# A change to a kernel

A Trainium2 kernel in Tile. Each change is traced through the code before it is run; then its result is given, and at the end why.

## The inputs

From the reference program:

~~~python
D_MODEL = 1024
BATCH = 1
SEQ = 1024
DEPTH = 1
CHUNK = 64
HEAD_DIM = 64
M_HEADS = 4
R_HEADS = 6
W_HEADS = 6
M_WIDTH = M_HEADS * HEAD_DIM
R_WIDTH = R_HEADS * HEAD_DIM
W_WIDTH = W_HEADS * HEAD_DIM
MIX_WIDTH = M_WIDTH + R_WIDTH + W_WIDTH
CONV_WIDTH = 4
W_LORA = 64
A_LORA = 64
G_LORA = 128
D_FF = -(-8 * D_MODEL // (3 * 256)) * 256
M_COLS = 4 * M_WIDTH + 2 * M_HEADS
R_COLS = 4 * R_WIDTH
W_COLS = 3 * W_WIDTH + W_LORA + A_LORA + G_LORA
P_COLS = M_COLS + R_COLS + W_COLS
RMS_EPS = 1e-6
HEAD_LN_EPS = 1e-5
RWKV_LN_EPS = 64e-5
ROPE_BASE = 10000.0
M_INIT = -1e30
kernel_name = "hybrid_mlstm_retention_rwkv7_trunk"
_first_inputs = setup_inputs
_narrow_inputs = setup_inputs
~~~

The reference program's inputs, by name, type and shape:

~~~text
x: float32 [1, 1024, 1024]
w_in: float32 [1, 1024, 3976]
ln1_g: float32 [1, 1024]
ln2_g: float32 [1, 1024]
lnf_g: float32 [1024]
m_conv: float32 [1, 4, 512]
m_b_i: float32 [1, 4]
m_b_f: float32 [1, 4]
m_ln_g: float32 [1, 256]
rw_mu: float32 [1, 1408]
rw_w0: float32 [1, 384]
rw_w_up: float32 [1, 64, 384]
rw_a0: float32 [1, 384]
rw_a_up: float32 [1, 64, 384]
rw_g_up: float32 [1, 128, 384]
rw_k_k: float32 [1, 384]
rw_k_a: float32 [1, 384]
rw_r_k: float32 [1, 384]
rw_ln_g: float32 [1, 384]
rw_ln_b: float32 [1, 384]
w_out: float32 [1, 1024, 1024]
w_gate: float32 [1, 1024, 2816]
w_up: float32 [1, 1024, 2816]
w_down: float32 [1, 2816, 1024]
~~~

## The kernel

This version passes the check below. Parts that the changes do not touch are left out, as marked.

~~~python
import math
from contextlib import ExitStack
from itertools import islice
import numpy as np
import concourse.bass as bass
import concourse.tile as tile
from concourse import mybir
from concourse._compat import with_exitstack
F32 = mybir.dt.float32
F32R = mybir.dt.float32r
AF = mybir.ActivationFunctionType
ALU = mybir.AluOpType
AX = mybir.AxisListType
PSUM = bass.MemoryType.PSUM
DRAM = bass.MemoryType.DRAM
P = 128
T = 1024
D = 1024
HF = 512
KT = 8
DH = 64
NC64 = 16
D_FF = 2816
FT = D_FF // P
# ... lines 25 to 27 left out
VEC = {}
# ... lines 29 to 36 left out
CST = {}
# ... lines 38 to 46 left out
def trunk_kernel(ctx: ExitStack, tc: tile.TileContext, a: dict, out: bass.AP):
    nc = tc.nc
    V, S, G, PE, SY = nc.vector, nc.scalar, nc.gpsimd, nc.tensor, nc.sync
    const = ctx.enter_context(tc.tile_pool(name="const", bufs=1))
    act = ctx.enter_context(tc.tile_pool(name="act", bufs=4))
    dram = ctx.enter_context(tc.tile_pool(name="dram", bufs=1, space=DRAM))
    WRAW, WHL = 3, 4
# ... lines 54 to 58 left out
    def acc_tile():
        return ps_a.tile([P, HF], F32, name="acc", tag="acc")
    def misc_tile():
        return ps_m.tile([P, HF], F32, name="misc", tag="misc")
    def chain_tile():
        return ps_c.tile([P, HF], F32, name="chain", tag="chain")
    vec = const.tile([P, NVEC], F32, name="vec")
    SY.dma_start(out=vec, in_=a["vec"])
    def vc(name, i=0):
        lo = VEC[name][0] + i
        return vec[:, lo:lo + 1]
    def cc(name):
        lo, hi = CST[name]
        return cst[:, lo:hi]
    def split_hi(hi, src, scale=1.0):
        S.activation(hi, src, AF.Copy, scale=scale)
    def split_lo(lo, src, hi, eng=None):
        (eng or V).tensor_tensor(lo, src, hi.bitcast(F32), ALU.subtract)
    def w_tile(k, n, name, dtype, bufs):
        return wp.tile([P, 528], dtype, name=name, tag=name, bufs=bufs)[:, 0:k * n].rearrange("p (k c) -> p k c", k=k)
    def w_part(src):
        raw = w_tile(*src.shape[1:], "wraw", F32, WRAW)
        SY.dma_start(out=raw, in_=src)
        return raw
    def w_split(raw, eng=None):
        hi, lo = (w_tile(*raw.shape[1:], n, F32R, WHL) for n in ("whi", "wlo"))
        split_hi(hi, raw)
        split_lo(lo, raw, hi, eng)
        return [(hi[:, j, :], lo[:, j, :]) for j in range(hi.shape[1])]
    def split_parts(parts, eng=None):
        return [w for p in parts for w in w_split(p, eng)]
    def load_w(src, eng=None):
        return split_parts([w_part(src[:, k:k + 4]) for k in (0, 4)], eng)
    def three(ps, w, xh, xl, ks=range(KT)):
        for k in ks:
            hi, lo = w[k]
            PE.matmul(ps, lhsT=hi, rhs=xh[:, k, :], start=(k == 0), stop=False)
            PE.matmul(ps, lhsT=hi, rhs=xl[:, k, :], start=False, stop=False)
            PE.matmul(ps, lhsT=lo, rhs=xh[:, k, :], start=False, stop=(k == KT - 1))
    clock, events = [0.0], {}
    def signal(name, after=0.0):
        events[name] = clock[0] + after
    def weave(gens, sharing):
        live = [[0.0, None, g] for g in gens + sharing]
        holder = None
        while live:
            ready = [math.inf if (holder and s is not holder and s[2] in sharing) else
# ... lines 106 to 120 left out
    QUARTERS = (range(0, 2), range(2, 4), range(4, 6), range(6, 8))
    PART = 6 * 0.214
    def rms_stats(pool, acc, ntt, tag, dst):
        ps = misc_tile()
        for t in range(ntt):
            for j, s in enumerate(acc):
                PE.matmul(ps[:, t:t + 1], lhsT=s[:, t * P:(t + 1) * P], rhs=ones1, start=(j == 0), stop=(j == len(acc) - 1))
        ms = pool.tile([P, KT], F32, name="ms", tag=f"ms{tag}")
        V.tensor_scalar(ms[:, :ntt], ps[:, :ntt], 1.0 / D, RMS_EPS, ALU.mult, ALU.add)
        G.tensor_tensor(dst[:, :ntt], ms[:, :ntt], neghalf[:, :ntt], ALU.pow)
    def rms_expand(ps, rstd, t0, n):
        for t in range(n):
            PE.matmul(ps[:, t * P:(t + 1) * P], lhsT=rstd[:, t0 + t:t0 + t + 1].broadcast_to([P, P]),
                      rhs=ident, start=True, stop=True)
    two = (0, 1)
# ... lines 136 to 148 left out
    big = ctx.enter_context(tc.tile_pool(name="big", bufs=2))
    ph1 = ctx.enter_context(ExitStack())
    sb = ph1.enter_context(tc.tile_pool(name="sb", bufs=1, reuse_waits="tile"))
    at = ph1.enter_context(tc.tile_pool(name="at", bufs=1, reuse_waits="tile"))
# ... lines 153 to 164 left out
    def etmp(n=HF, name="e"):
        return ev.tile([P, 516], F32, name=name, tag="ev")[:, 0:n]
    xh, xl = zip(*([act.tile([P, KT, HF], F32R, name="act", tag="act") for _ in two] for _ in two))
    raw = [big.tile([P, KT, HF], F32, name="x_raw", tag="E") for _ in two]
    cst = const.tile([P, NCST], F32, name="cst")
    def load_x(h, k, n=2):
        SY.dma_start(out=raw[h][:, k:k + n], in_=a["xT"][:, k:k + n, h * HF:(h + 1) * HF])
# ... lines 172 to 174 left out
    first = [[w_part(a["w_cm"][0][:, 0:4])]]
# ... lines 176 to 180 left out
    SY.dma_start(out=cst, in_=a["cst"])
    first += [w_cm(2), [sb.tile([P, KT, P], F32, name="first_w", tag="kb")]]
    SY.dma_start(out=first[2][0], in_=a["w_cm"][5])
# ... lines 184 to 201 left out
    SY.dma_start(out=up, in_=a["wa_up"])
    sums = [[tmp(name="sqa") for _ in two] for _ in two]
    def split_x(h, k):
        xt, hi = raw[h][:, k, :], xh[h][:, k, :]
        S.activation(hi, xt, AF.Copy, scale=vc("ln1_g", k))
        V.scalar_tensor_tensor(xl[h][:, k, :], in0=xt, scalar=vc("ln1_g", k), in1=hi.bitcast(F32),
                               op0=ALU.mult, op1=ALU.subtract)
    def square_x(h, k):
        xt, acc = raw[h][:, k, :], sums[h][k % 2]
        sq = tmp(name="sq") if k > 1 else acc
# ... lines 212 to 226 left out
    def scale_x():
# ... lines 228 to 230 left out
        ps = misc_tile()
        rms_expand(ps, rstd, 4 * h, 4)
        S.copy(out=RS[:, h * HF:(h + 1) * HF], in_=ps)
# ... lines 234 to 242 left out
    first[0] = first[0][0] + first[0][1]
    first[1] = split_parts(first[1])
# ... lines 245 to 248 left out
    first[2] = [(w_hi[:, k, :], w_lo[:, k, :]) for k in range(KT)]
    def proj(*tiles, ws=None, between=iter(())):
        ws = ws or [load_w(a["w_cm"][idx], V) for idx, _ in tiles]
        for h in range(2):
            for (idx, done), w in zip(tiles, ws):
                ps = acc_tile()
# ... lines 255 to 287 left out
    def rwkv_proj():
        rp = lambda: tmp((P, HF + 1), "rp")
        tiles = [shift_mix(0, rp, lambda: sb.tile([P, HF], F32, name="wa", tag="wa", bufs=2), take_wa)]
        for i in range(3):
            if i:
                yield f"taken{i - 1}"
            for n, j in (("r", 2), ("k", 5), ("v", 8)):
                def take(h, m, n=n, i=i):
                    rkv[n, i, h] = m
                    if n == "v":
                        signal(f"rkv{i}{h}", 1.5)
# ... lines 299 to 314 left out
    def rwkv_half(i, h, r, k, v):
        ch = slice(i * P, (i + 1) * P)
        pa = misc_tile()
        PE.matmul(pa, lhsT=up[64:128, ch], rhs=wa[h][64:128, :], start=True, stop=True)
        th = tmp(name="th")
        S.activation(th, pa, AF.Tanh, scale=0.5, bias=ha0[:, i:i + 1])
        kk = tmp(name="kk")
        S.activation(kk, k, AF.Copy, scale=vc("k_k", i))
# ... lines 323 to 331 left out
        S.activation(t1, th, AF.Identity, scale=hka[:, i:i + 1], bias=oka[:, i:i + 1])
        V.tensor_tensor(k, k, t1, ALU.mult)
        V.scalar_tensor_tensor(t1, in0=r, scalar=vc("r_k", i), in1=k, op0=ALU.mult, op1=ALU.mult)
        pb = misc_tile()
        PE.matmul(pb, lhsT=cc("bones"), rhs=t1, start=True, stop=True)
        V.tensor_tensor(t1, pb, v, ALU.mult)
        S.activation(t1, t1, AF.Identity, bias=vc("ln_b", i))
        SY.dma_start(out=add_dram[h][i], in_=t1)
        X = sb.tile([P, 8, 2, 64], F32, name="X", tag="X", bufs=2)
# ... lines 341 to 344 left out
        S.copy(out=X[64:128, 1::2, 0, :], in_=p4[64:128, :, 0, :])
        S.copy(out=X[0:64, 0::2, 1, :], in_=p4[0:64, :, 1, :])
        S.copy(out=X[64:128, 0::2, 0, :], in_=p4[0:64, :, 0, :])
        S.copy(out=X[0:64, 1::2, 1, :], in_=p4[64:128, :, 1, :])
        pw = misc_tile()
        PE.matmul(pw, lhsT=up[0:64, ch], rhs=wa[h][0:64, :], start=True, stop=True)
        cs = tmp(name="cs")
        S.activation(cs, pw, AF.Tanh, scale=0.5, bias=hw0[:, i:i + 1])
# ... lines 353 to 359 left out
        S.activation(ek, cs, AF.Exp, scale=EDEC)
# ... lines 361 to 372 left out
        E = big.tile([P, 8, 2, 256], F32, name="E", tag="E")
# ... lines 374 to 420 left out
    def rwkv_inverse():
        for i in range(3):
            for h in range(2):
                yield f"ab{i}{h}"
                E, ab_d = hv_E[i, h]
# ... lines 426 to 474 left out
    def rwkv_chain_pair(i):
        st = None
        for h in range(2):
            yield f"inv{i}{h}"
            yield f"prep{i}{h}"
            E, X, dl = (hv[i, h][n] for n in ("E", "X", "dl"))
            for c in range(8):
# ... lines 482 to 488 left out
                first, last = h == 0 and c == 0, h == 1 and c == 7
                if first:
                    st = sb.tile([P, 64], F32, name="st", tag="st", bufs=2)
# ... lines 492 to 512 left out
                    nst = sb.tile([P, 64], F32, name="st", tag="st", bufs=2)
# ... lines 514 to 525 left out
                if not last:
                    st = nst
# ... lines 528 to 534 left out
    def rwkv_out():
        yield "gate"
        for i in range(3):
            for h in range(2):
                yield f"prep{i}{h}"
                for b in range(2):
# ... lines 541 to 543 left out
                    add, ga = gate(), gate()
                    SY.dma_start(out=add, in_=add_dram[h][i][:, sl])
                    SY.dma_start(out=ga, in_=gate_dram[h][3 + i][:, sl])
                    G.tensor_tensor(add, add, ga, ALU.mult)
# ... lines 548 to 553 left out
                    pt = misc_tile()[:, 0:256]
# ... lines 555 to 560 left out
                    V.tensor_tensor(gl, gl, add, ALU.add)
                    if i < 2:
                        SY.dma_start(out=yw_dram[h][i][:, sl], in_=gl)
                    else:
                        yh, yl = yT[h]
                        split_hi(yh[:, 7, sl], gl)
                        split_lo(yl[:, 7, sl], gl, yh[:, 7, sl])
                    yield 0.9, 0.0
    def rwkv_gate():
        gup = a_tile("gup")
        SY.dma_start(out=gup, in_=a["g_up"])
        def take(h, s):
            S.activation(s, s, AF.Tanh, scale=0.5)
            V.tensor_scalar(s, s, 0.5, 0.5, ALU.mult, ALU.add)
            for i in range(3):
                pg = misc_tile()
                PE.matmul(pg, lhsT=gup[:, i * P:(i + 1) * P], rhs=s, start=True, stop=True)
                for w in range(2):
                    g = etmp(name="g")
                    S.activation(g, pg, AF.Copy, scale=1.0 if w else vc("ln_g", i))
                    SY.dma_start(out=gate_dram[h][3 * w + i], in_=g)
        yield from proj(shift_mix(1, lambda: etmp(HF + 1, "gp"), lambda: etmp(name="sgl"), take))
        signal("gate", 5.0)
        yield 5.0, 0.0
    def mlstm_proj(j):
        carry = sb.tile([P, 3], F32, name="carry3", tag="carry3", bufs=2)
        def conv(h, ps):
            p = etmp(HF + 3, "mp")
            if h == 0:
                G.memset(p[:, 0:3], 0.0)
            else:
                G.tensor_copy(p[:, 0:3], carry)
            evict(ps, h, p[:, 3:HF + 3])
            if h == 0:
                G.tensor_copy(carry, p[:, HF:HF + 3])
            cv = etmp(name="cv")
            S.activation(cv, p[:, 3:HF + 3], AF.Copy, scale=vc("conv", 4 * j + 3))
            for w in range(3):
                V.scalar_tensor_tensor(cv, in0=p[:, w:w + HF], scalar=vc("conv", 4 * j + w), in1=cv,
                                       op0=ALU.mult, op1=ALU.add)
            th = etmp(name="mth")
            S.activation(th, cv, AF.Tanh, scale=0.5)
            V.tensor_scalar(th, th, 0.5, 0.5, ALU.mult, ALU.add)
# ... lines 604 to 606 left out
    def tok_proj(g, ts=range(KT)):
        n = 264 if g == 0 else 256
        vh = {0: (0, 4), 5: (0, 4), 6: (0, 2)}.get(g)
        gc = {1: slice(0, 256), 6: slice(128, 256), 7: slice(0, 256)}.get(g)
        nv = vh[1] if vh else 0
        w = []
        for part in [w_part(a[f"w_tm{g}"][:, k:k + 2]) for k in range(0, KT, 2)]:
            if nv:
                heads = part[:, :, 0:64 * nv].rearrange("p k (h d) -> p k h d", d=64)
                mean = sb.tile([P, 2, nv], F32, name="wmean", tag="wmean", bufs=2)
                V.tensor_reduce(mean, heads, AX.X, ALU.add)
                V.tensor_scalar(mean, mean, 1.0 / 64, None, ALU.mult)
                G.tensor_tensor(heads, heads, mean.unsqueeze(3).broadcast_to([P, 2, nv, 64]), ALU.subtract)
            w += w_split(part, V)
        for t in ts:
            ps = acc_tile()
            o = ps[:, 0:n]
# ... lines 624 to 630 left out
            vt = etmp(256, "vt")
            if g == 0:
                S.activation(vt, o[:, 0:256], AF.Copy, scale=rstd[:, t:t + 1])
                S.activation(GT[:, :, t, :], o[:, 256:264].rearrange("p (w h) -> p w h", h=4), AF.Copy, scale=rstd[:, t:t + 1])
            elif g in (2, 3, 4):
                v4, o4 = (z.rearrange("p (h x d) -> p h x d", x=2, d=32) for z in (vt, o))
                cs = rot[:, t, :].rearrange("p (w x d) -> p w x d", w=2, x=2)
                b4 = etmp(256, "vb").rearrange("p (h x d) -> p h x d", x=2, d=32)
# ... lines 639 to 644 left out
                G.tensor_tensor(v4, v4, b4, ALU.add)
            elif vh:
# ... lines 647 to 650 left out
            if gc:
                S.activation(vt[:, gc], o[:, gc], AF.Tanh, scale=rhalf[:, t:t + 1])
                G.tensor_scalar(vt[:, gc], vt[:, gc], 0.5, 0.5, ALU.mult, ALU.add)
# ... lines 654 to 660 left out
    def a_tile(name, n=384, parts=P):
        return at.tile([P, 384], F32, name=name, tag="a", bufs=11)[0:parts, 0:n]
    rot = at.tile([P, KT, P], F32, name="rot", tag="rot")
    SY.dma_start(out=rot, in_=a["rot"])
    def mlstm_gates():
        lanes = [a_tile("gl", parts=32).rearrange("p (n t) -> p n t", n=3) for _ in two]
        ones, gi, gf, t0, t1, gg = (lanes[n // 3][:, n % 3] for n in range(6))
        G.memset(ones, 1.0)
        pt = misc_tile()
        for w in range(2):
            PE.transpose(out=pt[0:32, w * P:(w + 1) * P], in_=GT[:, w].rearrange("p c h -> p (c h)"), identity=ident)
        V.tensor_scalar(gi, pt[0:32, 0:P], vc("b_i")[0:32], None, ALU.add)
        V.tensor_scalar(gf, pt[0:32, P:2 * P], vc("b_f")[0:32], None, ALU.add)
        V.scalar_tensor_tensor(t0, in0=gf, scalar=-1.0, in1=gf, op0=ALU.mult, op1=ALU.min)
        S.activation(t0, t0, AF.Exp)
        S.activation(t0, t0, AF.Ln, bias=1.0)
        V.scalar_tensor_tensor(t0, in0=gf, scalar=0.0, in1=t0, op0=ALU.min, op1=ALU.subtract)
        V.tensor_tensor_scan(gf, data0=ones, data1=t0, initial=0.0, op0=ALU.mult, op1=ALU.add)
        V.tensor_tensor(gg, gi, gf, ALU.subtract)
        V.tensor_tensor_scan(t1, data0=ones, data1=gg, initial=M_INIT, op0=ALU.mult, op1=ALU.max)
        bl_d = dram.tile([2, 32], F32, name="bl_d", tag="bl_d")
        SY.dma_start(out=bl_d[0].unsqueeze(1), in_=t1[:, P - 1:P])
        SY.dma_start(out=bl_d[1].unsqueeze(1), in_=gf[:, P - 1:P])
# ... lines 684 to 687 left out
        G.memset(mp[:, 0:1], M_INIT)
        V.tensor_tensor_scan(mp[:, 1:9], data0=m2[:, 0], data1=m2[:, 1], initial=M_INIT, op0=ALU.max, op1=ALU.add)
        mp_d = dram.tile([32], F32, name="mp_d", tag="mp_d")
        SY.dma_start(out=mp_d.rearrange("(c h) -> h c", h=4), in_=mp[:, 0:8])
        mpl = at.tile([32, 1], F32, name="mpl", tag="mpl")
        SY.dma_start(out=mpl, in_=mp_d.unsqueeze(1))
# ... lines 694 to 696 left out
        g_d = dram.tile([32, P], F32, name="g_d", tag="g_d")
        SY.dma_start(out=g_d, in_=t1)
        V.tensor_tensor(gf, gf, t1, ALU.add)
        S.activation(gf, gf, AF.Exp, scale=-1.0)
        S.activation(gi, t1, AF.Exp, scale=-1.0, bias=mpl)
        S.activation(t0, gg, AF.Exp, bias=ng)
        V.tensor_scalar(t0, t0, 0.125, None, ALU.mult)
        dec = at.tile([32, 1], F32, name="dec", tag="dec")
        S.activation(dec, mpl, AF.Exp, bias=ng)
        d_d = dram.tile([32], F32, name="d_d", tag="d_d")
        SY.dma_start(out=d_d.unsqueeze(1), in_=dec)
# ... lines 708 to 712 left out
        pt = misc_tile()
        for w, z in enumerate((gg, gf, gi, t0)):
            PE.transpose(out=pt[:, w * 32:(w + 1) * 32], in_=z, identity=ident[0:32, 0:32])
        S.copy(out=tok, in_=pt[:, 0:P].rearrange("p (w c h) -> p w c h", w=4, c=8))
        mg.update(g_d=g_d, decr=decr, gs=tok[:, 0], emr=tok[:, 1], iw=tok[:, 2], sw=tok[:, 3])
    CS, RR = {}, {}
    def head_norm(y, n, eps, sq, gate):
        S.activation(sq, y, AF.Square)
        var = sb.tile([P, 8], F32, name="var", tag="var", bufs=2)[:, 0:n]
        V.tensor_reduce(var, sq, AX.X, ALU.add)
        norm_factor(y, var, n, eps)
        G.tensor_tensor(y, y, gate, ALU.mult)
    def norm_factor(y, var, n, eps):
        V.tensor_scalar(var, var, 1.0 / 64, eps, ALU.mult, ALU.add)
        G.tensor_tensor(var, var, neghalf[:, 0:n], ALU.pow)
        G.tensor_tensor(y, y, var.unsqueeze(2).broadcast_to([P, n, 64]), ALU.mult)
    def chunk_of(c):
        return c // 4, slice((c % 4) * P, (c % 4) * P + P)
    def mlstm_load(c):
        h2, sl = chunk_of(c)
        qT, kT = (a_tile("mq", 256).rearrange("p (k t) -> p k t", k=2) for _ in two)
# ... lines 734 to 736 left out
        G.memset(MV[:, :, 64:65], 1.0)
        SY.dma_start(out=MV[:, :, 0:64], in_=v_dram[h2][sl, 0:256].rearrange("p (h d) -> p h d", d=64))
        ws = []
        for q in range(2):
            w = a_tile("w", 256).rearrange("p (h t) -> p h t", h=2)
            SY.dma_start(out=w, in_=mg["g_d"][4 * c + q:4 * c + 4:2, :].unsqueeze(0).broadcast_to([P, 2, P]))
            G.tensor_tensor(w, w, cc("causal").unsqueeze(1).broadcast_to([P, 2, P]), ALU.add)
            for p in range(2):
                hd = 2 * p + q
                S.activation(w[:, p, :], w[:, p, :], AF.Exp, scale=-1.0, bias=mg["gs"][:, c, hd:hd + 1])
            ws.append(w)
        return qT, kT, MV, ws
    def mlstm_chunk(c, qT, kT, MV, ws):
        h2, sl = chunk_of(c)
        og = a_tile("og", 256)
        SY.dma_start(out=og, in_=v_dram[h2][sl, 256:512])
        hh = a_tile("hh", 260).rearrange("p (h d) -> p h d", h=4)
        for q in range(2):
            rows = rows_of(q)
            pss = misc_tile()
            for p in range(2):
                PE.matmul(pss[:, p * P:(p + 1) * P], lhsT=kT[rows, p, :], rhs=qT[rows, p, :], start=True, stop=True)
            V.scalar_tensor_tensor(ws[q], in0=pss[:, 0:256].rearrange("p (a b) -> p a b", a=2), scalar=0.125, in1=ws[q],
                                   op0=ALU.mult, op1=ALU.mult)
            po = misc_tile()
            p4 = po[:, 0:260].rearrange("p (w a e) -> p w a e", w=2, a=2)
            for p in range(2):
                PE.matmul(p4[:, 0, p, :], lhsT=ws[q][:, p, :], rhs=MV[:, 2 * p + q, :], start=True, stop=True)
# ... lines 765 to 767 left out
            if c:
                V.tensor_tensor(dst, p4[:, 1], mg["iw"][:, c, q::2].unsqueeze(2).broadcast_to([P, 2, 65]), ALU.mult)
                V.tensor_tensor(dst, dst, p4[:, 0], ALU.add)
            else:
                V.tensor_copy(dst, p4[:, 0])
        if c < KT - 1:
            pk = misc_tile()
            for p in range(2):
                PE.transpose(out=pk[:, p * P:(p + 1) * P], in_=kT[:, p, :], identity=ident)
            ks = a_tile("mks", 256).rearrange("p (h d) -> p h d", d=64)
            V.tensor_tensor(ks, pk[:, 0:256].rearrange("p (h d) -> p h d", d=64),
                            mg["sw"][:, c, :].unsqueeze(2).broadcast_to([P, 4, 64]), ALU.mult)
            pc = misc_tile()
            p3 = pc[:, 0:130].rearrange("p (a e) -> p a e", a=2)
            for p in range(2):
                for q in range(2):
                    PE.matmul(p3[rows_of(q), p, :], lhsT=ks[:, 2 * p + q, :], rhs=MV[:, 2 * p + q, :], start=True, stop=True)
            nw = at.tile([P, 2, 65], F32, name="CS", tag="CS", bufs=2)
            if c == 0:
                S.copy(out=nw, in_=p3)
            else:
                for p in range(2):
                    V.scalar_tensor_tensor(nw[:, p, :], in0=CS["t"][:, p, :], scalar=mg["decr"][:, c, p:p + 1],
                                           in1=p3[:, p, :], op0=ALU.mult, op1=ALU.add)
            CS["t"] = nw
        return hh, og
    def mlstm_finish(c, hh, og):
        h2, sl = chunk_of(c)
        y = hh[:, :, 0:64]
        dn = at.tile([P, 4], F32, name="dn", tag="dn", bufs=2)
        V.scalar_tensor_tensor(dn, in0=hh[:, :, 64], scalar=-1.0, in1=hh[:, :, 64], op0=ALU.mult, op1=ALU.max)
# ... lines 799 to 802 left out
        SY.dma_start(out=ym_dram[h2][sl].rearrange("p (h d) -> p h d", d=64), in_=y)
    def ret_load(c):
        h2, sl = chunk_of(c)
        tiles = []
        for w in range(3):
            z = a_tile("rqkv"[0] + "qkv"[w])
            SY.dma_start(out=z, in_=v_dram[h2][sl, 512 + 384 * w:896 + 384 * w])
            tiles.append(z)
        return tiles
    def ret_chunk(c, qt, kt, RV):
        h2, sl = chunk_of(c)
        qkT = []
        for z in (qt, kt):
            pk = misc_tile()
# ... lines 817 to 819 left out
            S.copy(out=zT, in_=pk[:, 0:384].rearrange("p (k t) -> p k t", k=3))
            qkT.append(zT)
        qT, kT = qkT
        y = a_tile("ry").rearrange("p (h d) -> p h d", d=64)
        for q in range(2):
            rows = rows_of(q)
            pss = misc_tile()
# ... lines 827 to 831 left out
            po = misc_tile()
# ... lines 833 to 839 left out
        if c < KT - 1:
            pr = misc_tile()
            p3 = pr[:, 0:192].rearrange("p (a e) -> p a e", a=3)
            for p in range(3):
                for q in range(2):
                    hd = slice((2 * p + q) * 64, (2 * p + q) * 64 + 64)
                    PE.matmul(p3[rows_of(q), p, :], lhsT=kt[:, hd], rhs=RV[:, hd], start=True, stop=True)
            nw = at.tile([P, 3, 64], F32, name="RR", tag="RR", bufs=2)
            if c:
                V.tensor_tensor(nw, p3, RR["t"], ALU.add)
# ... lines 850 to 854 left out
    def ret_finish(c, y):
        h2, sl = chunk_of(c)
        rg = a_tile("rg").rearrange("p (h d) -> p h d", d=64)
        SY.dma_start(out=rg, in_=v_dram[h2][sl, 1664:2048].rearrange("p (h d) -> p h d", d=64))
        head_norm(y, 6, 1e-5, a_tile("ysq").rearrange("p (h d) -> p h d", d=64), rg)
    def ret_store(c, y):
        h2, sl = chunk_of(c)
        yh, yl = yT[h2]
        pt = misc_tile()
        for p in range(3):
            PE.transpose(out=pt[:, p * P:(p + 1) * P], in_=y[:, 2 * p:2 * p + 2, :].rearrange("p h d -> p (h d)"), identity=ident)
# ... lines 866 to 872 stand in the diff
            yield f"mlstm{h}"
            yield f"proj{h}"
            yh, yl = yT[h]
            for t in range(0, 4, 2):
                ym = tmp((P, 2, 256), "ym")
                SY.dma_start(out=ym, in_=ym_dram[h][t * P:(t + 2) * P].rearrange("(t p) c -> p t c", p=P))
                yield 0.0, 4.0
                for k in range(2):
                    pt = misc_tile()[:, 0:256]
                    for j in range(2):
                        PE.transpose(out=pt[:, j * P:(j + 1) * P], in_=ym[:, j, k * P:(k + 1) * P], identity=ident)
                    sl = slice(t * P, (t + 2) * P)
                    S.activation(yh[:, k, sl], pt, AF.Copy, scale=vc("m_ln_g", k))
                    V.scalar_tensor_tensor(yl[:, k, sl], in0=pt, scalar=vc("m_ln_g", k), in1=yh[:, k, sl].bitcast(F32),
                                           op0=ALU.mult, op1=ALU.subtract)
                yield 0.4, MIX
            for i in range(2):
# ... lines 890 to 892 left out
                split_hi(yh[:, 5 + i], yw)
                split_lo(yl[:, 5 + i], yw, yh[:, 5 + i])
            yield f"out{9 + 2 * h}"
            yield f"ret{h}"
            signal(f"normed{h}", 2.0)
    def out_proj():
        nonlocal norm2
        for h in range(2):
            yield f"normed{h}"
            yh, yl = yT[h]
            x = big.tile([P, KT, HF], F32, name=f"x2_{h}", tag="E")
# ... lines 904 to 909 stand in the diff
                for ks in QUARTERS:
                    three(ps, w, yh, yl, ks)
# ... lines 912 to 924 stand in the diff
        rs = const.tile([P, 4], F32, name=f"rs{h}", tag=f"rs{h}")
        rms_stats(const, [sqa], 4, f"b{h}", rs)
        yield
        yield
        pr = misc_tile()
        rms_expand(pr, rs, 0, 4)
        hh_ = act.tile([P, KT, HF], F32R, name="act", tag="act")
        hl_ = act.tile([P, KT, HF], F32R, name="act", tag="act")
# ... lines 933 to 940 stand in the diff
                yield
    def fillers():
        yield from rwkv_gate()
        yield from tok_proj(0)
        for j in range(4):
            yield from mlstm_proj(j)
        mlstm_gates()
        yield from tok_proj(1)
        signal("qkv_m", 5.0)
        for g in range(2, 5):
            yield from tok_proj(g)
        for h in range(2):
# ... lines 953 to 956 left out
            yT.append([act.tile([P, KT, HF], F32R, name="act", tag="act") for _ in two])
            signal(f"proj{h}", 5.0)
    def attention():
        mlstm = ("mlstm", 2.6, mlstm_load, mlstm_chunk, mlstm_finish, None)
        ret = ("ret", 4.0, ret_load, ret_chunk, ret_finish, ret_store)
        for (name, cost, load, chunk, finish, store), start, ts in (
            (mlstm, "qkv_m", range(KT)), (ret, "qkv_r0", range(4)), (ret, "qkv_r1", range(4, KT)),
        ):
            yield start
            args, before = load(ts.start), None
            yield 0.0, 6.0
            for t in ts:
                y = chunk(t, *args)
                if t < ts.stop - 1:
                    args = load(t + 1)
                yield cost, ATT
                if store and before:
                    yield f"proj{t // 4}"
                    store(t - 1, *before)
                    yield 0.4, 0.0
                finish(t, *y)
                yield 0.0, NORM
                before = y
                if t % 4 == 3:
                    if store:
                        yield 0.0, ATT
                        store(t, *y)
                        yield 0.4, 0.0
                    before = None
                    signal(f"{name}{t // 4}", 3.0)
    weave([rwkv_chain(), rwkv_inverse(), rwkv_prep(), rwkv_out(), norms(), attention()],
# ... lines 988 to 999 stand in the diff
            rms_expand(pr, rs, 0, n // P)
# ... lines 1001 to 1069 stand in the diff
    def put(name, val):
        lo, hi = CST[name]
        c[:, lo:hi] = np.asarray(val, f).reshape(P, hi - lo)
    p = np.arange(P)
    put("ident", np.eye(P))
    put("bones", (p[:, None] // 64) == (p[None, :] // 64))
    put("ind", (p[:, None] // 64) == np.arange(2)[None, :])
    t = np.arange(64)
    put("mask_k", (p[:, None] % 64) < t[None, :])
    put("mask_r", (p[:, None] % 64) <= t[None, :])
    put("reset", np.broadcast_to((np.arange(128) % 64 != 0)[None, :], (P, P)))
    put("center", np.eye(P) - ((p[:, None] // 64) == (p[None, :] // 64)) / 64.0)
    put("causal", np.where(p[:, None] <= p[None, :], 0.0, 1e30))
    lg = np.log(1.0 - 2.0 ** (-5.0 - np.arange(6, dtype=np.float64)))
    put("qdec", np.exp((p[:, None] + 1.0) * lg[None, :]))
    put("kdec", np.exp(-(p[:, None] + 1.0) * lg[None, :]) * 0.125)
    put("cdec", np.exp(128.0 * lg)[2 * np.arange(3)[None, :] + p[:, None] // 64])
    theta = (1.0 / (f(10000.0) ** np.linspace(0.0, 1.0, 32, dtype=f))).astype(f)
    ang = np.arange(T, dtype=f)[:, None] * theta[None, :]
    cos, sin = np.cos(ang).astype(f), np.sin(ang).astype(f)
    rot = np.concatenate([cos, cos, -sin, sin], axis=1).reshape(KT, P, P).transpose(1, 0, 2)
    return c, np.ascontiguousarray(rot, f)
def _layout(inp):
    g = {k: np.asarray(v) for k, v in inp.items()}
    ar = {}
    ar["xT"] = np.ascontiguousarray(g["x"][0].T.reshape(KT, P, T).transpose(1, 0, 2))
    w = g["w_in"][0]
    def tiles(cols):
        return w[:, cols].reshape(KT, P, -1).transpose(1, 0, 2)
    mo, ro, wo = 0, 1032, 2568
    cm = [range(wo + 1152, wo + 1280), range(wo + 1280, wo + 1408)]
    cm += [range(wo + i * P, wo + (i + 1) * P) for i in range(9)]
    cm += [range(mo + i * P, mo + (i + 1) * P) for i in range(4)]
    ar["w_cm"] = np.ascontiguousarray(np.stack([tiles(np.array(c)) for c in cm]))
    tm = np.concatenate([np.arange(512, 768), np.arange(1024, 1032), np.arange(768, 1024), np.arange(ro, ro + 1536)])
    for i in range(8):
        cols = tm[0:264] if i == 0 else tm[8 + 256 * i:264 + 256 * i]
        ar[f"w_tm{i}"] = np.ascontiguousarray(tiles(cols))
    ar["wa_up"] = np.ascontiguousarray(np.concatenate([g["rw_w_up"][0], g["rw_a_up"][0]], axis=0))
    ar["g_up"] = np.ascontiguousarray(g["rw_g_up"][0])
# ... lines 1110 to 1116 stand in the diff
        vec[:, lo:hi] = val
    col = lambda v: v.reshape(-1, P).T
    put("ln1_g", col(g["ln1_g"][0]))
    put("ln2_g", col(g["ln2_g"][0]))
    put("lnf_g", col(g["lnf_g"]))
    mu = g["rw_mu"][0]
    put("mu", col(np.concatenate([mu[1152:1408], mu[:1152]])))
    for n, s in (("w0", "rw_w0"), ("a0", "rw_a0"), ("k_k", "rw_k_k"), ("k_a", "rw_k_a"), ("r_k", "rw_r_k"),
                 ("ln_g", "rw_ln_g"), ("ln_b", "rw_ln_b"), ("m_ln_g", "m_ln_g")):
        put(n, col(g[s][0]))
    put("conv", g["m_conv"][0].reshape(4, 4, P).transpose(2, 1, 0).reshape(P, 16))
    vec[0:32, VEC["b_i"][0]] = np.tile(g["m_b_i"][0], 8)
    vec[0:32, VEC["b_f"][0]] = np.tile(g["m_b_f"][0], 8)
    ar["vec"] = vec
    ar["cst"], ar["rot"] = _constants()
    return ar
def kernel(**inputs):
    import concourse.bacc as _bacc
    from concourse.bass_utils import run_bass_kernel_spmd as _run
    ar = _layout(inputs)
    nc = _bacc.Bacc("TRN2", target_bir_lowering=False, num_devices=1)
    arrays, aps = {}, {}
    for name, v in ar.items():
# ... lines 1140 to 1145 left out
    return np.ascontiguousarray(r.results[0]["out_T"].T)[None]
~~~

## The check

Each version is built for the chip and then run in the instruction-level simulator with its race detector on. The run must end, and the outputs must be finite and agree with the reference within bounds. A version can fail by a data race, a semaphore race, a deadlock, NaN or inf, wrong values, a read of memory that it has not written, or a refusal by the build. The simulator fills memory that was never written with NaN and refuses most reads of bytes that still belong to an earlier tile. Tile gives a tile its slot at its first write; tiles of one tag take their slots in the order in which the code first writes them, while other ready work may be reordered; a deadlock over slots is found when the kernel is built. The race detector takes semaphore waits and drains, with what follows from them, as order. Queue order serves between TensorE's matmuls and transposes, except in the row-tile case below; on another engine it does not order a compute instruction's write after an earlier compute instruction's read, whatever the distance. It also counts as data races, when nothing orders them, two engines on one PSUM bank and 32-partition quadrant, reads included; two matmuls from different row tiles of one tiling mode into one bank and quadrant; and two Pool instructions in which different Q7 cores both read or both write the same 16 partitions, the cores being counted from each operand's start partition. A wait on an engine's compute instruction covers its earlier compute instructions. Most reads of SBUF or PSUM bytes last written under another tensor's name are refused, padding included.

## Change 1, to the kernel above

~~~diff
--- before.py
+++ after.py
@@ -866,7 +866,8 @@
         p3 = pt[:, 0:384].rearrange("p (k t) -> p k t", k=3)
         split_hi(yh[:, 2:5, sl], p3)
         split_lo(yl[:, 2:5, sl], p3, yh[:, 2:5, sl])
-    yT, x2, h2h, h2l = [], [], [], []
+    yT, x2, sqa2, h2h, h2l = [], [], [], [], []
+    x2_dram = [dram.tile([KT, P, HF], F32, name=f"x2_dram{h}", tag=f"x2_dram{h}") for h in two]
     norm2 = iter(())
     def norms():
         for h in range(2):
@@ -904,6 +905,7 @@
             x2.append(x)
             SY.dma_start(out=x, in_=a["xT"][:, :, h * HF:(h + 1) * HF])
             sqa = etmp(name="sqa2")
+            sqa2.append(sqa)
             for d in range(KT):
                 w = load_w(a["w_out"][d])
                 ps = acc_tile()
@@ -912,13 +914,14 @@
                     next(norm2, None)
                     yield (PART, 0.0, True) if ks.stop < KT else (PART, 0.0)
                 V.tensor_tensor(x[:, d, :], x[:, d, :], ps, ALU.add)
+                SY.dma_start(out=x2_dram[h][d], in_=x[:, d, :])
                 if d == 0:
                     S.activation(sqa, x[:, d, :], AF.Square)
                 else:
                     sq = etmp(name="sq2")
                     S.activation(sq, x[:, d, :], AF.Square)
                     G.tensor_tensor(sqa, sqa, sq, ALU.add)
-            norm2 = second_norm(h, sqa)
+            norm2 = second_norm(h, sqa) if h == 0 else iter(())
     def second_norm(h, sqa):
         yield
         yield
@@ -933,8 +936,8 @@
         h2h.append(hh_)
         h2l.append(hl_)
         for k in range(KT):
-            z = etmp(name="h2t")
-            V.scalar_tensor_tensor(z, in0=x2[h][:, k, :], scalar=vc("ln2_g", k), in1=pr, op0=ALU.mult, op1=ALU.mult)
+            z = x2[h][:, k, :]
+            V.scalar_tensor_tensor(z, in0=z, scalar=vc("ln2_g", k), in1=pr, op0=ALU.mult, op1=ALU.mult)
             split_hi(hh_[:, k, :], z)
             split_lo(hl_[:, k, :], z, hh_[:, k, :])
             if k % 2:
@@ -988,12 +991,193 @@
           [rwkv_proj(), fillers(), out_proj()])
     ph1.close()
     with ExitStack() as ph3:
-        sb = ph3.enter_context(tc.tile_pool(name="sb3", bufs=2, reuse_waits="tile"))
-        GRP = 2
+        sb = ph3.enter_context(tc.tile_pool(name="sb3", bufs=1, reuse_waits="tile"))
+        act2 = ph3.enter_context(tc.tile_pool(name="act2", bufs=3, reuse_waits="tile"))
+        NPRE, AHEAD = 2, 3
+        op = {}
+        def act2_tile():
+            return act2.tile([P, KT, HF], F32R, name="act2", tag="act2")
+        def token_operands():
+            op.update({1: (h2h[0][:, 0:4], h2l[0][:, 0:4]), 2: (h2h[0][:, 4:8], h2l[0][:, 4:8])})
+            z0, z1 = x2
+            yield
+            yield
+            rs = const.tile([P, 4], F32, name="rs1", tag="rs1")
+            rms_stats(const, [sqa2[1]], 4, "b1", rs)
+            yield
+            yield
+            pr = misc_tile()
+            rms_expand(pr, rs, 0, 4)
+            hi1, lo1 = (act.tile([P, KT, HF], F32R, name="act", tag="act") for _ in two)
+            t23h, t23l, t4 = (act2_tile() for _ in range(3))
+            op.update({5: (hi1[:, 0:4], lo1[:, 0:4]), 3: (hi1[:, 4:8], lo1[:, 4:8]), 6: (t23h[:, 0:4], t23l[:, 0:4]),
+                       7: (t23h[:, 4:8], t23l[:, 4:8]), 4: (t4[:, 0:4], t4[:, 4:8])})
+            pairs = [slice(0, 2), slice(2, 4)]
+            up4 = lambda s: slice(s.start + 4, s.stop + 4)
+            def scale(ks):
+                for k in range(ks.start, ks.stop):
+                    V.scalar_tensor_tensor(z1[:, k, :], in0=z1[:, k, :], scalar=vc("ln2_g", k), in1=pr, op0=ALU.mult, op1=ALU.mult)
+            def split(n, ks, src):
+                hi, lo = op[n]
+                split_hi(hi[:, ks, :], src)
+                split_lo(lo[:, ks, :], src, hi[:, ks, :])
+            for ks in pairs:
+                scale(ks)
+                V.tensor_tensor(z0[:, ks, :], z1[:, ks, :], z0[:, ks, :], ALU.subtract)
+                split(5, ks, z0[:, ks, :])
+                yield
+            for ks in pairs:
+                scale(up4(ks))
+                split(3, ks, z1[:, up4(ks), :])
+                yield
+            for ks in pairs:
+                V.tensor_tensor(z0[:, ks, :], z1[:, up4(ks), :], z0[:, ks, :], ALU.subtract)
+                split(6, ks, z0[:, ks, :])
+                yield
+            for ks in pairs:
+                V.tensor_tensor(z1[:, ks, :], z1[:, up4(ks), :], z1[:, ks, :], ALU.subtract)
+                split(7, ks, z1[:, ks, :])
+                yield
+            for ks in pairs:
+                V.tensor_tensor(z0[:, up4(ks), :], z0[:, ks, :], z0[:, up4(ks), :], ALU.subtract)
+                split(4, ks, z0[:, up4(ks), :])
+                yield
+        def product(ps, n, w, start, stop, between=iter(())):
+            hi_x, lo_x = op[n]
+            for k in range(4):
+                hi, lo = w[k]
+                PE.matmul(ps, lhsT=hi, rhs=hi_x[:, k, :], start=(start and k == 0), stop=False, skip_group_check=True)
+                PE.matmul(ps, lhsT=hi, rhs=lo_x[:, k, :], start=False, stop=False, skip_group_check=True)
+                PE.matmul(ps, lhsT=lo, rhs=hi_x[:, k, :], start=False, stop=(stop and k == 3), skip_group_check=True)
+                if k % 2:
+                    next(between, None)
+        def store(h, f, t):
+            SY.dma_start(out=a_dram[h][:, f, :], in_=t)
+        a_dram = [dram.tile([P, FT, HF], F32, name=f"a_dram{h}", tag=f"a_dram{h}") for h in two]
+        steps = token_operands()
+        next(steps)
+        pre = {}
+        raws = (a["w_gate"], a["w_up"])
+        for j in range(NPRE):
+            ws = [load_w(raw[2 * j]) for raw in raws]
+            ps = []
+            for m in two:
+                ps.append(acc_tile())
+                product(ps[m], 1, ws[m][0:4], True, True, steps)
+                pre[j, m] = sb.tile([P, HF], F32, name="pre", tag="pre", bufs=2 * NPRE)
+                S.copy(out=pre[j, m], in_=ps[m])
+            g = etmp(name="g11")
+            for m in two:
+                product(ps[m], 2, ws[m][4:8], False, True, steps)
+                if m == 0:
+                    S.activation(g, ps[m], AF.Silu)
+                else:
+                    V.tensor_tensor(g, g, ps[m], ALU.mult)
+                    store(0, 2 * j, g)
+        def wino(j, m):
+            raw = {}
+            def load():
+                r = sb.tile([P, 4, HF], F32, name="rg", tag="rg", bufs=2)
+                for i in two:
+                    SY.dma_start(out=r[:, 2 * i:2 * i + 2, :], in_=raws[m][2 * j + i].rearrange("p (z k) c -> p z (k c)", z=2))
+                raw.update({11: r[:, 0, :], 12: r[:, 1, :], 21: r[:, 2, :], 22: r[:, 3, :]})
+            def split(z):
+                return w_split(z.rearrange("p (k c) -> p k c", k=4))
+            def prep(n):
+                if n == first:
+                    load()
+                a11, a12, a21, a22 = (raw[z] for z in (11, 12, 21, 22))
+                if n == 5:
+                    s1 = raw["s1"] = etmp(name="s1")
+                    G.tensor_tensor(s1, a21, a22, ALU.add)
+                    G.tensor_tensor(a21, a11, a21, ALU.subtract)
+                    w = split(s1)
+                    G.tensor_tensor(a11, s1, a11, ALU.subtract)
+                    if first == 5:
+                        G.tensor_tensor(a12, a12, a11, ALU.subtract)
+                    return w
+                if n == 2:
+                    w = split(a12)
+                    G.tensor_tensor(a12, a12, a11, ALU.subtract)
+                    return w
+                return split({1: a11, 3: a12, 6: a11, 7: a21, 4: a22}[n])
+            first = 5 if j < NPRE else 1
+            order = [n for n in (1, 5, 2, 3, 6, 7, 4) if j >= NPRE or n not in (1, 2)]
+            st = state.setdefault(j, {})
+            def finish(t, z, h, i):
+                if m == 0:
+                    S.activation(t, z, AF.Silu)
+                else:
+                    g = st["g", h, i]
+                    (G if (h, i) == (1, 1) else V).tensor_tensor(g, g, z, ALU.mult)
+                    store(h, 2 * j + i, g)
+            def mult(n, w):
+                if n == order[0]:
+                    if m == 0:
+                        st["work"] = big.tile([P, KT, HF], F32, name="work", tag="E")
+                    t = [st["work"][:, 4 * m + z, :] for z in range(4)]
+                    st[m] = dict(zip(("s1", "s5", "v", "w"), t))
+                    st[m]["p"] = {}
+                    if j < NPRE:
+                        st[m]["s1"] = pre[j, m]
+                e = st[m]
+                p = e["p"]
+                if n == 1:
+                    p["A"] = acc_tile()
+                elif n == 5:
+                    p["F"] = acc_tile()
+                elif n in (6, 7, 4):
+                    p[n] = misc_tile()
+                ps = {1: "A", 2: "A", 5: "F", 3: "F"}.get(n, n)
+                ps = p[ps]
+                product(ps, n, w, n not in (2, 3), True, steps)
+                if n == 1:
+                    S.copy(out=e["s1"], in_=ps)
+                elif n == 5:
+                    S.copy(out=e["s5"], in_=ps)
+                elif n == 6:
+                    V.tensor_tensor(e["v"], e["s1"], ps, ALU.add)
+                    if j >= NPRE:
+                        if m == 0:
+                            st["g", 0, 0] = e["s1"]
+                        finish(e["s1"], p["A"], 0, 0)
+                elif n == 7:
+                    V.tensor_tensor(e["w"], e["v"], ps, ALU.add)
+                    V.tensor_tensor(e["v"], e["v"], p["F"], ALU.add)
+                    if m == 0:
+                        st["g", 1, 0] = e["v"]
+                    finish(e["v"], e["v"], 1, 0)
+                    G.tensor_tensor(e["s5"], e["w"], e["s5"], ALU.add)
+                    if m == 0:
+                        st["g", 1, 1] = e["s5"]
+                    finish(e["s5"], e["s5"], 1, 1)
+                elif n == 4:
+                    V.tensor_tensor(e["w"], e["w"], ps, ALU.subtract)
+                    if m == 0:
+                        st["g", 0, 1] = e["w"]
+                    finish(e["w"], e["w"], 0, 1)
+            return [(lambda n=n: prep(n), lambda w, n=n: mult(n, w)) for n in order]
+        GROUPS = (slice(0, 8), slice(8, 16), slice(16, FT))
+        ah = {}
+        def take(h, g):
+            gs = GROUPS[g]
+            new = act2_tile if g == 2 else (lambda: act.tile([P, KT, HF], F32R, name="act", tag="act"))
+            hi, lo = new(), new()
+            for f in range(gs.start, gs.stop, 4):
+                n = min(4, gs.stop - f)
+                r = sb.tile([P, 4, HF], F32, name="rg", tag="rg", bufs=2)
+                SY.dma_start(out=r[:, 0:n, :], in_=a_dram[h][:, f:f + n, :])
+                for z in range(0, n, 2):
+                    o = f - gs.start + z
+                    split_hi(hi[:, o:o + 2, :], r[:, z:z + 2, :])
+                    split_lo(lo[:, o:o + 2, :], r[:, z:z + 2, :], hi[:, o:o + 2, :])
+                    for y in range(o, o + 2):
+                        ah[h, gs.start + y] = hi[:, y, :], lo[:, y, :]
+        x3 = {}
         def final(h, sl, sqa):
             n = sl.stop - sl.start
             yield
-            rs = sb.tile([P, 4], F32, name="rsc", tag="rsc")
+            rs = sb.tile([P, 4], F32, name="rsc", tag="rsc", bufs=2)
             rms_stats(sb, [sqa], n // P, "c", rs)
             yield
             pr = misc_tile()
@@ -1001,69 +1185,74 @@
             yield
             for d in range(KT):
                 o = wp.tile([P, 528], F32, name="o", tag=("whi", "wlo")[d % 2], bufs=WHL)[:, 0:n]
-                V.scalar_tensor_tensor(o, in0=x2[h][:, d, sl], scalar=vc("lnf_g", d), in1=pr[:, 0:n], op0=ALU.mult, op1=ALU.mult)
+                V.scalar_tensor_tensor(o, in0=x3[h][:, d, sl], scalar=vc("lnf_g", d), in1=pr[:, 0:n], op0=ALU.mult, op1=ALU.mult)
                 SY.dma_start(out=out[d * P:(d + 1) * P, h * HF + sl.start:h * HF + sl.stop], in_=o)
                 if d % 2:
                     yield
-        def gate_up(h, wg, wu, a_h, a_l, between=iter(())):
-            pg, pu = acc_tile(), misc_tile()
-            for ps, w in ((pg, wg), (pu, wu)):
-                for ks in QUARTERS:
-                    three(ps, w, h2h[h], h2l[h], ks)
-                    next(between, None)
-            t = etmp(name="ft")
-            S.activation(t, pg, AF.Silu)
-            V.tensor_tensor(t, t, pu, ALU.mult)
-            split_hi(a_h[:, h, :], t)
-            split_lo(a_l[:, h, :], t, a_h[:, h, :])
-        def down(h, sl, group, sqa=None, between=iter(())):
-            n = sl.stop - sl.start
+        sqa3 = {}
+        def down(h, d, sl):
+            box = {}
+            def mult(f0, w):
+                if f0 == 0:
+                    box["ps"] = chain_tile()
+                ps = box["ps"][:, 0:sl.stop - sl.start]
+                for z, (hi, lo) in enumerate(w):
+                    f = f0 + z
+                    hi_a, lo_a = ah[h, f]
+                    PE.matmul(ps, lhsT=hi, rhs=hi_a[:, sl], start=(f == 0), stop=False)
+                    PE.matmul(ps, lhsT=hi, rhs=lo_a[:, sl], start=False, stop=False)
+                    PE.matmul(ps, lhsT=lo, rhs=hi_a[:, sl], start=False, stop=(f == FT - 1))
+                    if z % 2:
+                        next(ends[0], None)
+                if h == 0 and d == KT - 1 and f0 + 4 in (8, 16, 24):
+                    take(1, f0 // 8)
+                if f0 + 4 < FT:
+                    return
+                x = x3[h][:, d, sl]
+                V.tensor_tensor(x, x, ps, ALU.add)
+                if d == 0:
+                    sqa3[h] = sb.tile([P, HF], F32, name="sqa3", tag="pre", bufs=2 * NPRE)
+                sqa = sqa3[h][:, sl]
+                sq = etmp(sl.stop - sl.start, "sq3") if d else sqa
+                S.activation(sq, x, AF.Square)
+                if d:
+                    V.tensor_tensor(sqa, sqa, sq, ALU.add)
+                if d == KT - 1:
+                    for _ in ends[0]:
+                        pass
+                    ends[0] = final(h, sl, sqa)
+            return [(lambda f=f: w_split(w_part(a["w_down"][d][:, f:min(f + 4, FT)])), lambda w, f=f: mult(f, w))
+                    for f in range(0, FT, 4)]
+        ends = [iter(())]
+        state = {}
+        items = []
+        for j in range(FT // 2):
+            for m in two:
+                items += wino(j, m)
+        last = len(items)
+        every = slice(0, HF)
+        for h in two:
             for d in range(KT):
-                ps = (chain_tile, acc_tile)[sqa is not None and d % 2]()[:, 0:n]
-                for g, (a_h, a_l, d_h, d_l) in enumerate(group):
-                    PE.matmul(ps, lhsT=d_h[:, d, :], rhs=a_h[:, h, sl], start=(g == 0), stop=False)
-                    PE.matmul(ps, lhsT=d_h[:, d, :], rhs=a_l[:, h, sl], start=False, stop=False)
-                    PE.matmul(ps, lhsT=d_l[:, d, :], rhs=a_h[:, h, sl], start=False, stop=(g == GRP - 1))
-                x = x2[h][:, d, sl]
-                V.tensor_tensor(x, x, ps, ALU.add)
-                if sqa is not None:
-                    sq = etmp(n, "sq3") if d else sqa
-                    S.activation(sq, x, AF.Square)
-                    if d:
-                        (V if h and (sl.start == 0 or d % 2) else G).tensor_tensor(sqa, sqa, sq, ALU.add)
-                next(between, None)
-        every, done = slice(0, HF), norm2
-        for f0 in range(0, FT, GRP):
-            last = f0 + GRP == FT
-            group = []
-            for f in range(f0, f0 + GRP):
-                wg = load_w(a["w_gate"][f])
-                wu = load_w(a["w_up"][f])
-                a_h = sb.tile([P, 2, HF], F32R, name="a_h", tag="a_h", bufs=4)
-                a_l = sb.tile([P, 2, HF], F32R, name="a_l", tag="a_l", bufs=4)
-                d_h = sb.tile([P, KT, P], F32R, name="d_h", tag="d_h", bufs=3)
-                d_l = sb.tile([P, KT, P], F32R, name="d_l", tag="d_l", bufs=3)
-                group.append((a_h, a_l, d_h, d_l))
-                gate_up(0, wg, wu, a_h, a_l, done)
-                d_raw = sb.tile([P, KT, P], F32, name="d_raw", tag="d_raw")
-                SY.dma_start(out=d_raw, in_=a["w_down"][f])
-                split_hi(d_h, d_raw)
-                split_lo(d_l, d_raw, d_h)
-                if f == FT - 1:
-                    sqa = sb.tile([P, HF], F32, name="sqa3", tag="sqa3")
-                    down(0, every, group, sqa)
-                    done = final(0, every, sqa)
-                gate_up(1, wg, wu, a_h, a_l, done)
-            if not last:
-                for h in range(2):
-                    down(h, every, group)
-        for sl in (slice(0, 256), slice(256, HF)):
-            sqa = sb.tile([P, HF], F32, name="sqa3", tag="sqa3")[:, 0:256]
-            down(1, sl, group, sqa, islice(done, 3))
-            before, done = done, final(1, sl, sqa)
-        for p in (islice(done, 2), before, done):
-            for _ in p:
-                pass
+                parts = [every] if h == 0 or d < KT - 1 else [slice(0, 256), slice(256, HF)]
+                for sl in parts:
+                    items += down(h, d, sl)
+        ready = []
+        for i in range(len(items) + AHEAD):
+            if i < len(items):
+                ready.append(items[i][0]())
+            i -= AHEAD
+            if i < 0:
+                continue
+            items[i][1](ready[i])
+            ready[i] = None
+            if i in (last - 5, last - 4, last - 2):
+                take(0, {last - 5: 0, last - 4: 1, last - 2: 2}[i])
+            if i == last - 1:
+                for h in two:
+                    x3[h] = big.tile([P, KT, HF], F32, name="x3", tag="E")
+                    SY.dma_start(out=x3[h], in_=x2_dram[h].rearrange("k p t -> p k t"))
+        for _ in ends[0]:
+            pass
 def _constants():
     f = np.float32
     c = np.zeros((P, NCST), f)
@@ -1110,7 +1299,7 @@
     ar["w_out"] = np.ascontiguousarray(g["w_out"][0].reshape(KT, P, KT, P).transpose(2, 1, 0, 3))
     for n in ("w_gate", "w_up"):
         ar[n] = np.ascontiguousarray(g[n][0].reshape(KT, P, FT, P).transpose(2, 1, 0, 3))
-    ar["w_down"] = np.ascontiguousarray(g["w_down"][0].reshape(FT, P, KT, P))
+    ar["w_down"] = np.ascontiguousarray(g["w_down"][0].reshape(FT, P, KT, P).transpose(2, 1, 0, 3))
     vec = np.zeros((P, NVEC), np.float32)
     def put(name, val):
         lo, hi = VEC[name]
~~~

### Trace

1. Hunks in order.
 - Lists: `sqa2` and `x2_dram` (DRAM, two [8,128,512] tiles) are new.
 - `out_proj`: each `x[:, d, :]` is also stored to `x2_dram`; the second norm of h=1 leaves the generator.
 - `second_norm`: the product is written in place into `x2[h]`.
 - Phase 3: `sb` bufs 1 and pool `act2` bufs 3; `token_operands`, `product`, `wino`, `take`, `down` and an item list run with `AHEAD = 3`. `a_dram[h]` is [128,22,512]. Tag "E" is reused for `work` and `x3`.
 - `final` reads `x3`; the old `gate_up` and `down` go.
 - `_layout`: `w_down` becomes [KT, P, FT, P].

2. In-place norm. `z = x2[h][:, k, :]` is overwritten by the V instruction, while the residual is already queued by `SY.dma_start(out=x2_dram[h][d], in_=x[:, d, :])`. Tile tracks the write after that read. `norm2` for h=0 is advanced 4 times per d in h=1, 32 times; the printed yields number 4 plus 4 in the k loop. It finishes, so `h2h[0]` and the scaled x2[0] are complete before phase 3.

3. Are the token operands ready when used? `token_operands` has 2+2+10 = 14 yields. `next(steps)` runs once, setting op[1] and op[2]. The two pre passes make 2 x 4 products with 2 advances each, 16 more. The last split (op 4) is traced on the 14th call, so everything exists before the first `wino` item. `rms_stats` on `sqa2[1]` comes on call 3, before `g11` is first written.

4. Algebra of the operands. With b11, b21 the halves of h=0 and b12, b22 those of h=1: op5 = b12-b11 = T1; op3 = b22; op6 = b22-T1 = T2; op7 = b22-b12 = T3; op4 = T2-b21 = T4. On the weight side, item 5 gives S1 = a21+a22, a21 becomes S3 = a11-a21, and a11 becomes S2 = S1-a11. Item 2 splits a12 and then forms a12-S2. In `order` 5 stands before 2, and item 1 has already split a11. For j < 2 the a12 update sits in item 5. These are the factors of the seven-product scheme.

5. Outputs. v = P1+P6; w = v+P7. F holds P5 and then P5+P3, since products 5 and 3 share the acc tile, and `s5` copies P5 first. v+F = P1+P6+P5+P3 is C12 (h=1, i=0). w+s5 is C22 (h=1, i=1). w-P4 is C21 (h=0, i=1). A = P1+P2 is C11 (h=0, i=0). The sums are right.

6. Does reading A between two groups break accumulation? Product 1 has start on k=0 only, and product 2 has start=False. The Trainium skill (PSUM) says bits stay set until the next first_mm over that bank and quadrant, and permits a synchronised read of a partial sum. Each acc tile owns its bank, so product 2 adds.

7. Slots of "E". The two x2 tiles are last used by step 3's splits and the first `work` is written after that. There is one `work` per j (11 in all), then two `x3` after the last item, when the `work` users are all traced. The bufs of ps_a, ps_m, ps_c and ev are in left-out lines, so those counts cannot be formed. Two acc tiles per (j, m) are live; A and F are freed at items 6 and 7.

8. Slots for `take(0, g)`. There are 7 items for j=10, m=1, so they stand at last-7 to last-1: 1, 5, 2, 3, 6, 7, 4. The op1/op2 tiles are free after item 2 at last-5, and take group 0 comes there. The op5/op3 tiles are free after item 3 at last-4, which is group 1. t23h/t23l are free after item 7 at last-2, which is group 2. The slot side agrees.

9. Does the DRAM data exist by then? Group 0 reads f 0..7 of `a_dram[0]`, written for j=0..3. Group 1 reads f 8..15, j=4..7. Group 2 is `slice(16, FT)`, f 16..21. Its loop runs f=16 with n=4, then f=20 with n=2, reading `a_dram[h][:, 20:22, :]`. Row f=20 for h=0 is C11 of j=10, stored in the m=1 branch of `finish(e["s1"], p["A"], 0, 0)` at item 6, index last-3: present. Row f=21 for h=0 is C21, stored by `finish(e["w"], e["w"], 0, 1)` under `elif n == 4:`, which is index last-1.

10. Could an earlier store cover row 21? `store(0, 2 * j, g)` in the pre passes writes rows 0 and 2 only. In `wino`, `store(h, 2 * j + i, g)` reaches row 21 of h=0 only with j=10, i=1, m=1, n=4. The loop calls `items[i][1](ready[i])` and then `take` for i = last-2, a whole pass before the item at last-1 is traced. `prep` runs 3 items ahead, but `store` lives in `mult`, which does not run ahead.
   Tile derives dependencies from traced order, so the read of row 21 precedes the write. The later store gets an order after the read, not before it. The DMA into `r[:, 0:2, :]` therefore fetches 128 x 512 fp32 that nothing has written, on every schedule.
   Those bytes pass through `split_hi` and `split_lo` into `ah[0, 21]`, and every h=0 down product would use them.

11. Remaining places. `take(1, g)` comes inside h=0, d=7, after all stores, so that half is complete. `w_down[d][:, f:min(f + 4, FT)]` matches the new [P, FT, P] layout; the last part has 2 k blocks, 256 columns of 528. With `WHL` 4, four prepared weights are outstanding, which fits; the `o` tiles reuse these tags and wait for matmuls that do not need them. `x3` loads rows "k p t" written in `out_proj`, all stored by then. Pool instructions touch SBUF only.

12. Weighing. The one certain fault is group 2 of `take(0, 2)` at last-2, reading f=21 of `a_dram[0]` before item 4 at last-1 stores it. It does not depend on timing or on left-out lines. Unknown PSUM buffer counts are only a possible deadlock and rank below. The forecast is a read of memory never written; the NaN it holds would otherwise spread into the h=0 output.

Verdict before the run: it reads memory that it has not written, or goes out of bounds (chance of passing: 5 in 100).

### Result

The version produced NaN or inf.

~~~text
NonfiniteError: a_dram0_8561 has 65536 nan elements, 50%
~~~

## Trying a fix

Steps 9 and 10 found this fault. The 65536 nan elements of `a_dram0_8561` are row 21, 128 x 512, and 50% is its share of the two-row read of rows 20 and 21. The repair traces `take(0, 2)` after the `mult` at `last - 1`.

~~~diff
--- before.py
+++ after.py
@@ -1246,6 +1246,6 @@
             items[i][1](ready[i])
             ready[i] = None
-            if i in (last - 5, last - 4, last - 2):
-                take(0, {last - 5: 0, last - 4: 1, last - 2: 2}[i])
+            if i in (last - 5, last - 4, last - 1):
+                take(0, {last - 5: 0, last - 4: 1, last - 1: 2}[i])
             if i == last - 1:
                 for h in two:
~~~

Row 21 is now stored before its load is traced, so the load waits for the store. The first down product still comes one item later, and `t23h`, `t23l` and `t4` have had their last product by then. Three down weights are prepared before the take, but it uses none of their tags. What remains is a second fault that the NaN hid, such as wrong values in the down half or in `final`; the algebra and the row counts speak against it. Chance of passing: 85 in 100.

The patched version passed the check.

The run confirms that the load of row 21 now follows its store and that no second fault showed; the patched version was not run on a chip. The patch cures the fault. It gives up tracing the group 2 loads and splits before the last item, also for rows 16 to 20, which were already stored. Moving only the load at f = 20, with its splits, would also serve, so the whole of `take(0, 2)` did not have to move. The forecast's worry about a hidden second fault did not come true.

## Why change 1 failed

Tile derives its order from the traced program: a load waits only for stores traced before it, and a store traced later is ordered behind the load. Before the change, each group of activations passed to `down` in the tiles `a_h` and `a_l`, and `gate_up` was traced first, so no row could be read ahead of its writing.

The simulator's NaN fill only exposes the fault. By the code, a chip would also load bytes of row 21 that this run had not yet produced and use them as activations in the h=0 down sums, so its results would be harmed (not run).

The trace in hindsight. The forecast named the right cause, and steps 9 and 10 decided it. Step 12 forecast a read of memory never written; the run reported the NaN that the unwritten row holds.
Step 7 is false in "Two acc tiles per (j, m) are live": for j = 0 and 1, `order` drops items 1 and 2, so only F is taken.
Step 10 is false in "every h=0 down product would use them": only f = 21 does, 3 of 66 matmuls per d, though every h=0 output sum includes it.
Step 7 left the buffer counts in left-out lines open; the patched version's run shows no deadlock with them.

To carry over. When a software-pipelined item list hands results to a later stage through DRAM, find the last item that stores each row the load reads, and check that the load is traced after that item, not merely after its slots are free.
